# RWKV stage: decay split and cumulative product on the vector engine, with a separate buffer for the per-sequence values of the sample tile

A Trainium2 kernel in raw Bass, reviewed for correctness before it was run.

## The reference

~~~python
import math
import jax
import jax.numpy as jnp
from jax import lax
import numpy as np
D_MODEL = 1024
BATCH = 1
SEQ = 1024
DEPTH = 1
DEC_BATCH = 8
DEC_SEQ = 16
PAST_LEN = 256
CHUNK = 64
N_MEM = 256
D_MIX = D_MODEL
D_RWKV = D_MIX // 2
RWKV_HEAD = 64
RWKV_HEADS = D_RWKV // RWKV_HEAD
W_LORA = 64
A_LORA = 64
G_LORA = 128
C_RWKV = 3 * D_RWKV + W_LORA + A_LORA + G_LORA
D_DIFF = D_MIX - D_RWKV
DIFF_HEADS = 4
DIFF_V = D_DIFF // DIFF_HEADS
DIFF_QK = DIFF_V // 2
C_DIFF_QK = DIFF_HEADS * 2 * DIFF_QK
C_DIFF = 2 * C_DIFF_QK + D_DIFF
C_IN = C_RWKV + C_DIFF
MEM_HEADS = 4
MEM_HEAD = D_MODEL // MEM_HEADS
N_GROUPS = 4
EXPERTS_PER_GROUP = 8
N_EXPERTS = N_GROUPS * EXPERTS_PER_GROUP
TOP_K = 2
D_EXPERT = D_MODEL // 2
MOE_BLOCK = 128
Q_BLOCK = 128
DEEPNORM_ALPHA = (2.0 * DEPTH) ** 0.25
DEEPNORM_BETA = (8.0 * DEPTH) ** -0.25
LN_EPS = 1e-5
RMS_EPS = 1e-5
RWKV_GN_EPS = 64e-5
NEG_INF = -1e30
kernel_name = 'hybrid_rwkv7_diffattn_hmoe_stream'
def layer_norm(x, g, b):
    xf = x.astype(jnp.float32)
    mu = jnp.mean(xf, -1, keepdims=True)
    var = jnp.mean(jnp.square(xf - mu), -1, keepdims=True)
    y = (xf - mu) * lax.rsqrt(var + LN_EPS) * g.astype(jnp.float32) + b.astype(jnp.float32)
    return y.astype(x.dtype)
def alibi_slopes():
    return jnp.asarray(np.array([2.0 ** (-8.0 * (h + 1) / DIFF_HEADS) for h in range(DIFF_HEADS)], np.float32))
def rwkv_scan(state0, r, w, k, v, kk, a):
    def step(s, inp):
        r_t, w_t, k_t, v_t, kk_t, a_t = inp
        sa = jnp.einsum('bhvk,bhk->bhv', s, -kk_t)
        s = (s * w_t[:, :, None, :] + sa[..., None] * (kk_t * a_t)[:, :, None, :]
             + v_t[..., None] * k_t[:, :, None, :])
        return s, jnp.einsum('bhvk,bhk->bhv', s, r_t)
    xs = tuple(jnp.swapaxes(t, 0, 1) for t in (r, w, k, v, kk, a))
    s_final, o = lax.scan(step, state0, xs)
    return s_final, jnp.swapaxes(o, 0, 1)
def rwkv_branch(p_a, shift_prev, state0, lp):
    B, S, _ = p_a.shape
    f32 = jnp.float32
    p_prev = jnp.concatenate([shift_prev.astype(p_a.dtype), p_a[:, :-1]], axis=1)
    ps = p_a + (p_prev - p_a) * lp['rwkv_mu']
    r = ps[..., :D_RWKV]
    k = ps[..., D_RWKV:2 * D_RWKV]
    v = ps[..., 2 * D_RWKV:3 * D_RWKV]
    o0 = 3 * D_RWKV
    w_lo = ps[..., o0:o0 + W_LORA]
    a_lo = ps[..., o0 + W_LORA:o0 + W_LORA + A_LORA]
    g_lo = ps[..., o0 + W_LORA + A_LORA:]
    w_log = -jax.nn.softplus(-(lp['rwkv_w0'] + jnp.tanh(w_lo) @ lp['rwkv_w2'])) - 0.5
    decay = jnp.exp(-jnp.exp(w_log.astype(f32)))
    a = jax.nn.sigmoid(lp['rwkv_a0'] + a_lo @ lp['rwkv_a2'])
    g = jax.nn.sigmoid(g_lo) @ lp['rwkv_g2']
    kk = (k * lp['rwkv_k_k']).reshape(B, S, RWKV_HEADS, RWKV_HEAD).astype(f32)
    kk = kk / jnp.maximum(jnp.sqrt(jnp.sum(jnp.square(kk), -1, keepdims=True)), 1e-12)
    k = k * (1.0 + (a - 1.0) * lp['rwkv_k_a'])
    hd = lambda t: t.reshape(B, S, RWKV_HEADS, RWKV_HEAD).astype(f32)
    rh, kh, vh, ah, wh = hd(r), hd(k), hd(v), hd(a), hd(decay)
    state, o = rwkv_scan(state0.astype(f32), rh, wh, kh, vh, kk, ah)
    mu = jnp.mean(o, -1, keepdims=True)
    var = jnp.mean(jnp.square(o - mu), -1, keepdims=True)
    o = ((o - mu) * lax.rsqrt(var + RWKV_GN_EPS)).reshape(B, S, D_RWKV)
    o = o * lp['rwkv_ln_w'].astype(f32) + lp['rwkv_ln_b'].astype(f32)
    bonus = jnp.sum(rh * kh * lp['rwkv_r_k'].astype(f32), -1, keepdims=True) * vh
    o = (o + bonus.reshape(B, S, D_RWKV)) * g.astype(f32)
    return o.astype(p_a.dtype), state, p_a[:, -1:]
def split_diff(p_b):
    B, S, _ = p_b.shape
    q = p_b[..., :C_DIFF_QK].reshape(B, S, DIFF_HEADS, 2 * DIFF_QK)
    k = p_b[..., C_DIFF_QK:2 * C_DIFF_QK].reshape(B, S, DIFF_HEADS, 2 * DIFF_QK)
    v = p_b[..., 2 * C_DIFF_QK:].reshape(B, S, DIFF_HEADS, DIFF_V)
    t = lambda z: jnp.transpose(z, (0, 2, 1, 3))
    return t(q), t(k), t(v)
def diff_lambda(lq1, lk1, lq2, lk2, lam_init):
    f = lambda z: z.astype(jnp.float32)
    return jnp.exp(jnp.sum(f(lq1) * f(lk1))) - jnp.exp(jnp.sum(f(lq2) * f(lk2))) + lam_init
def diff_attend(q, k, v, q_pos, k_pos, lam):
    B, H, Q, _ = q.shape
    K = k.shape[2]
    qh = q.reshape(B, H, Q, 2, DIFF_QK)
    kh = k.reshape(B, H, K, 2, DIFF_QK)
    s = jnp.einsum('bhqcd,bhkcd->bhcqk', qh, kh).astype(jnp.float32) * (DIFF_QK ** -0.5)
    dist = jnp.abs(q_pos[:, None] - k_pos[None, :]).astype(jnp.float32)
    s = s - alibi_slopes()[None, :, None, None, None] * dist
    visible = (k_pos[None, :] // CHUNK) <= (q_pos[:, None] // CHUNK)
    s = jnp.where(visible, s, NEG_INF)
    pr = jax.nn.softmax(s, axis=-1)
    attn = pr[:, :, 0] - lam * pr[:, :, 1]
    return jnp.einsum('bhqk,bhkd->bhqd', attn.astype(v.dtype), v)
def diff_attend_prompt(q, k, v, lam):
    B, H, S, C = q.shape
    nb = S // Q_BLOCK
    pos = jnp.arange(S, dtype=jnp.int32)
    qb = jnp.moveaxis(q.reshape(B, H, nb, Q_BLOCK, C), 2, 0)
    pb = pos.reshape(nb, Q_BLOCK)
    out = lax.map(lambda z: diff_attend(z[0], k, v, z[1], pos, lam), (qb, pb))
    return jnp.moveaxis(out, 0, 2).reshape(B, H, S, DIFF_V)
def diff_output(o, subln, lam_init):
    B, H, S, _ = o.shape
    of = o.astype(jnp.float32)
    of = of * lax.rsqrt(jnp.mean(jnp.square(of), -1, keepdims=True) + RMS_EPS)
    of = of * subln.astype(jnp.float32) * (1.0 - lam_init)
    return jnp.transpose(of, (0, 2, 1, 3)).reshape(B, S, D_DIFF).astype(o.dtype)
def mem_attend(h, mk, mv, wq, wo):
    B, S, _ = h.shape
    q = (h @ wq).reshape(B, S, MEM_HEADS, MEM_HEAD)
    k = mk.reshape(B, -1, MEM_HEADS, MEM_HEAD).astype(q.dtype)
    v = mv.reshape(B, -1, MEM_HEADS, MEM_HEAD).astype(q.dtype)
    s = jnp.einsum('bqhd,bkhd->bhqk', q, k).astype(jnp.float32) * (MEM_HEAD ** -0.5)
    p = jax.nn.softmax(s, axis=-1).astype(v.dtype)
    o = jnp.einsum('bhqk,bkhd->bqhd', p, v).reshape(B, S, D_MODEL)
    return o @ wo
def moe_dispatch(xf, expert, gates, w1, w3, w2):
    T, D = xf.shape
    A = T * TOP_K
    e = expert.reshape(A)
    tok = jnp.arange(A, dtype=jnp.int32) // TOP_K
    order = jnp.argsort(e)
    e_s = e[order]
    counts = jnp.bincount(e, length=N_EXPERTS)
    padded = (counts + MOE_BLOCK - 1) // MOE_BLOCK * MOE_BLOCK
    starts = jnp.cumsum(counts) - counts
    pends = jnp.cumsum(padded)
    pstarts = pends - padded
    dest = pstarts[e_s] + (jnp.arange(A, dtype=jnp.int32) - starts[e_s])
    nblk = -(-A // MOE_BLOCK) + N_EXPERTS
    P = nblk * MOE_BLOCK
    slot_tok = jnp.full((P,), T, jnp.int32).at[dest].set(tok[order])
    slot_gate = jnp.zeros((P,), gates.dtype).at[dest].set(gates.reshape(A)[order])
    blk_start = jnp.arange(nblk, dtype=jnp.int32) * MOE_BLOCK
    blk_exp = jnp.minimum(jnp.searchsorted(pends, blk_start, side='right'), N_EXPERTS - 1)
    x_pad = jnp.concatenate([xf, jnp.zeros((1, D), xf.dtype)], axis=0)
    def run(z):
        tb, gb, eb = z
        xb = x_pad[tb]
        hb = jax.nn.silu(xb @ w1[eb]) * (xb @ w3[eb])
        return (hb @ w2[eb]) * gb[:, None]
    yb = lax.map(run, (slot_tok.reshape(nblk, MOE_BLOCK), slot_gate.reshape(nblk, MOE_BLOCK), blk_exp))
    y = jnp.zeros((T + 1, D), yb.dtype).at[slot_tok].add(yb.reshape(P, D))
    return y[:T]
def hier_moe(h, lp):
    B, S, D = h.shape
    T = B * S
    f32 = jnp.float32
    xf = h.reshape(T, D)
    g_logit = (xf @ lp['moe_w_group']).astype(f32) + lp['moe_b_group'].astype(f32)
    grp = jnp.argmax(g_logit, axis=-1).astype(jnp.int32)
    g_prob = jnp.take_along_axis(jax.nn.softmax(g_logit, -1), grp[:, None], axis=-1)
    e_logit = ((xf @ lp['moe_w_expert']).astype(f32) + lp['moe_b_expert'].astype(f32))
    e_logit = e_logit.reshape(T, N_GROUPS, EXPERTS_PER_GROUP)
    e_logit = jnp.take_along_axis(e_logit, grp[:, None, None], axis=1)[:, 0]
    top_val, top_idx = lax.top_k(e_logit, TOP_K)
    gates = g_prob * jax.nn.softmax(top_val, axis=-1)
    expert = grp[:, None] * EXPERTS_PER_GROUP + top_idx.astype(jnp.int32)
    y = moe_dispatch(xf, expert, gates.astype(h.dtype), lp['moe_w1'], lp['moe_w3'], lp['moe_w2'])
    return y.reshape(B, S, D)
def trunk_layer(x, shift_prev, rwkv_state0, past_k, past_v, mk, mv, lp, lam_init):
    B, S, _ = x.shape
    p = x @ lp['w_in']
    p_a, p_b = p[..., :C_RWKV], p[..., C_RWKV:]
    o_a, rwkv_state, shift_new = rwkv_branch(p_a, shift_prev, rwkv_state0, lp)
    q, k, v = split_diff(p_b)
    lam = diff_lambda(lp['diff_lq1'], lp['diff_lk1'], lp['diff_lq2'], lp['diff_lk2'], lam_init)
    if past_k is None:
        o_b = diff_attend_prompt(q, k, v, lam)
    else:
        P = past_k.shape[2]
        k_all = jnp.concatenate([past_k.astype(k.dtype), k], axis=2)
        v_all = jnp.concatenate([past_v.astype(v.dtype), v], axis=2)
        q_pos = P + jnp.arange(S, dtype=jnp.int32)
        k_pos = jnp.arange(P + S, dtype=jnp.int32)
        o_b = diff_attend(q, k_all, v_all, q_pos, k_pos, lam)
    mix = jnp.concatenate([o_a, diff_output(o_b, lp['diff_subln'], lam_init)], axis=-1) @ lp['w_out']
    h1 = layer_norm(DEEPNORM_ALPHA * x + mix, lp['ln1_g'], lp['ln1_b'])
    h2 = layer_norm(DEEPNORM_ALPHA * h1 + mem_attend(h1, mk, mv, lp['mem_wq'], lp['mem_wo']),
                    lp['ln2_g'], lp['ln2_b'])
    y = layer_norm(DEEPNORM_ALPHA * h2 + hier_moe(h2, lp), lp['ln3_g'], lp['ln3_b'])
    return y, k, v, rwkv_state, shift_new
def setup_inputs(seed: int = 0) -> dict:
    key = jax.random.key(seed)
    ks = jax.random.split(key, 44)
    f32 = jnp.float32
    L = DEPTH
    inv = D_MODEL ** -0.5
    def nrm(i, shape, scale=1.0):
        return jax.random.normal(ks[i], shape, f32) * scale
    def gain(i, shape, base=1.0):
        return base + 0.05 * jax.random.normal(ks[i], shape, f32)
    return {
        'x_prompt': nrm(0, (BATCH, SEQ, D_MODEL)),
        'x_sample': nrm(1, (DEC_BATCH, DEC_SEQ, D_MODEL)),
        'mem_prompt': nrm(2, (BATCH, N_MEM, D_MODEL)),
        'cache_diff_k': nrm(3, (L, DEC_BATCH, DIFF_HEADS, PAST_LEN, 2 * DIFF_QK)),
        'cache_diff_v': nrm(4, (L, DEC_BATCH, DIFF_HEADS, PAST_LEN, DIFF_V)),
        'cache_mem_k': nrm(5, (L, DEC_BATCH, N_MEM, D_MODEL)),
        'cache_mem_v': nrm(6, (L, DEC_BATCH, N_MEM, D_MODEL)),
        'state_rwkv': nrm(7, (L, DEC_BATCH, RWKV_HEADS, RWKV_HEAD, RWKV_HEAD), 0.5),
        'state_shift': nrm(8, (L, DEC_BATCH, 1, C_RWKV)),
        'w_in': nrm(9, (L, D_MODEL, C_IN), inv),
        'rwkv_mu': jax.random.uniform(ks[10], (L, C_RWKV), f32),
        'rwkv_w0': nrm(11, (L, D_RWKV), 0.5),
        'rwkv_w2': nrm(12, (L, W_LORA, D_RWKV), 0.5 * W_LORA ** -0.5),
        'rwkv_a0': nrm(13, (L, D_RWKV), 0.1),
        'rwkv_a2': nrm(14, (L, A_LORA, D_RWKV), A_LORA ** -0.5),
        'rwkv_g2': nrm(15, (L, G_LORA, D_RWKV), G_LORA ** -0.5),
        'rwkv_k_k': gain(16, (L, D_RWKV), 0.85),
        'rwkv_k_a': gain(17, (L, D_RWKV)),
        'rwkv_r_k': nrm(18, (L, RWKV_HEADS, RWKV_HEAD), 0.1),
        'rwkv_ln_w': gain(19, (L, D_RWKV)),
        'rwkv_ln_b': nrm(20, (L, D_RWKV), 0.02),
        'diff_lq1': nrm(21, (L, DIFF_QK), 0.1),
        'diff_lk1': nrm(22, (L, DIFF_QK), 0.1),
        'diff_lq2': nrm(23, (L, DIFF_QK), 0.1),
        'diff_lk2': nrm(24, (L, DIFF_QK), 0.1),
        'diff_subln': gain(25, (L, DIFF_V)),
        'w_out': nrm(26, (L, D_MIX, D_MODEL), D_MIX ** -0.5 * DEEPNORM_BETA),
        'ln1_g': gain(27, (L, D_MODEL)),
        'ln1_b': nrm(28, (L, D_MODEL), 0.02),
        'mem_wq': nrm(29, (L, D_MODEL, D_MODEL), inv),
        'mem_wk': nrm(30, (L, D_MODEL, D_MODEL), inv),
        'mem_wv': nrm(31, (L, D_MODEL, D_MODEL), inv),
        'mem_wo': nrm(32, (L, D_MODEL, D_MODEL), inv * DEEPNORM_BETA),
        'ln2_g': gain(33, (L, D_MODEL)),
        'ln2_b': nrm(34, (L, D_MODEL), 0.02),
        'moe_w_group': nrm(35, (L, D_MODEL, N_GROUPS), inv),
        'moe_b_group': nrm(36, (L, N_GROUPS), 0.01),
        'moe_w_expert': nrm(37, (L, D_MODEL, N_EXPERTS), inv),
        'moe_b_expert': nrm(38, (L, N_EXPERTS), 0.01),
        'moe_w1': nrm(39, (L, N_EXPERTS, D_MODEL, D_EXPERT), inv),
        'moe_w3': nrm(40, (L, N_EXPERTS, D_MODEL, D_EXPERT), inv),
        'moe_w2': nrm(41, (L, N_EXPERTS, D_EXPERT, D_MODEL), D_EXPERT ** -0.5 * DEEPNORM_BETA),
        'ln3_g': gain(42, (L, D_MODEL)),
        'ln3_b': nrm(43, (L, D_MODEL), 0.02),
    }
def reference(x_prompt, x_sample, mem_prompt, cache_diff_k, cache_diff_v, cache_mem_k, cache_mem_v,
              state_rwkv, state_shift, w_in, rwkv_mu, rwkv_w0, rwkv_w2, rwkv_a0, rwkv_a2, rwkv_g2,
              rwkv_k_k, rwkv_k_a, rwkv_r_k, rwkv_ln_w, rwkv_ln_b, diff_lq1, diff_lk1, diff_lq2, diff_lk2,
              diff_subln, w_out, ln1_g, ln1_b, mem_wq, mem_wk, mem_wv, mem_wo, ln2_g, ln2_b,
              moe_w_group, moe_b_group, moe_w_expert, moe_b_expert, moe_w1, moe_w3, moe_w2, ln3_g, ln3_b):
    B = x_prompt.shape[0]
    yp, ys = x_prompt, x_sample
    pk, pv, pmk, pmv, prw, psh = [], [], [], [], [], []
    sk, sv, srw, ssh = [], [], [], []
    for l in range(DEPTH):
        lp = {
            'w_in': w_in[l], 'rwkv_mu': rwkv_mu[l], 'rwkv_w0': rwkv_w0[l], 'rwkv_w2': rwkv_w2[l],
            'rwkv_a0': rwkv_a0[l], 'rwkv_a2': rwkv_a2[l], 'rwkv_g2': rwkv_g2[l], 'rwkv_k_k': rwkv_k_k[l],
            'rwkv_k_a': rwkv_k_a[l], 'rwkv_r_k': rwkv_r_k[l], 'rwkv_ln_w': rwkv_ln_w[l],
            'rwkv_ln_b': rwkv_ln_b[l], 'diff_lq1': diff_lq1[l], 'diff_lk1': diff_lk1[l],
            'diff_lq2': diff_lq2[l], 'diff_lk2': diff_lk2[l], 'diff_subln': diff_subln[l],
            'w_out': w_out[l], 'ln1_g': ln1_g[l], 'ln1_b': ln1_b[l], 'mem_wq': mem_wq[l],
            'mem_wo': mem_wo[l], 'ln2_g': ln2_g[l], 'ln2_b': ln2_b[l],
            'moe_w_group': moe_w_group[l], 'moe_b_group': moe_b_group[l],
            'moe_w_expert': moe_w_expert[l], 'moe_b_expert': moe_b_expert[l],
            'moe_w1': moe_w1[l], 'moe_w3': moe_w3[l], 'moe_w2': moe_w2[l],
            'ln3_g': ln3_g[l], 'ln3_b': ln3_b[l],
        }
        lam_init = 0.8 - 0.6 * math.exp(-0.3 * l)
        mk_p = mem_prompt @ mem_wk[l]
        mv_p = mem_prompt @ mem_wv[l]
        yp, k_p, v_p, st_p, sh_p = trunk_layer(
            yp, jnp.zeros((B, 1, C_RWKV), yp.dtype),
            jnp.zeros((B, RWKV_HEADS, RWKV_HEAD, RWKV_HEAD), jnp.float32),
            None, None, mk_p, mv_p, lp, lam_init)
        ys, k_s, v_s, st_s, sh_s = trunk_layer(
            ys, state_shift[l], state_rwkv[l], cache_diff_k[l], cache_diff_v[l],
            cache_mem_k[l], cache_mem_v[l], lp, lam_init)
        pk.append(k_p)
        pv.append(v_p)
        pmk.append(mk_p)
        pmv.append(mv_p)
        prw.append(st_p)
        psh.append(sh_p)
        sk.append(k_s)
        sv.append(v_s)
        srw.append(st_s)
        ssh.append(sh_s)
    return (yp, ys, jnp.stack(pk), jnp.stack(pv), jnp.stack(pmk), jnp.stack(pmv), jnp.stack(prw),
            jnp.stack(psh), jnp.stack(sk), jnp.stack(sv), jnp.stack(srw), jnp.stack(ssh))
_drawn_inputs = setup_inputs
def setup_inputs(seed=0):
    import zlib
    import numpy as np
    out = dict(_drawn_inputs(seed))
    spreads = {}
    factors = {'rwkv_k_k': 23.865,
     'rwkv_ln_w': 4.047,
     'rwkv_ln_b': 17.51,
     'diff_lq1': 4.305,
     'diff_lk1': 6.132,
     'diff_subln': 3.151,
     'moe_b_group': 5.871,
     'moe_b_expert': 20.352,
     'ln3_b': 2.84}
    for name, (base, spread) in spreads.items():
        noise = np.random.default_rng([zlib.crc32(name.encode()), seed]).standard_normal(out[name].shape)
        drawn = base * np.exp(spread * noise) if base else spread * noise
        out[name] = jnp.asarray(drawn.astype(out[name].dtype))
    for name, factor in factors.items():
        out[name] = (out[name] * factor).astype(out[name].dtype)
    return out
~~~

## The kernel before

This version passed the check below.

Parts that the change does not touch are left out, as marked.

~~~python
from contextlib import ExitStack
import concourse.bass as bass
from concourse import mybir
F32 = mybir.dt.float32
I32 = mybir.dt.int32
ALU = mybir.AluOpType
ACT = mybir.ActivationFunctionType
AX = mybir.AxisListType
ds = bass.ds
P = 128
D = 1024
KT = D // P
SEQ = 1024
PT = SEQ // P
DB, DS = 8, 16
T = SEQ + DB * DS
NT = T // P
CHUNK = 64
HEADS = 4
QK = 64
C_RWKV = 1792
D_RWKV = 512
C_IN = 3328
PAST = 256
N_MEM = 256
NEG = -1e30
LAM_INIT = 0.2
ALPHA = 2.0 ** 0.25
LN_EPS = 1e-5
HALF = 512
# ... lines 31 to 74 left out
def attention_heads(nc, xT, mixT, ident, fixed, io):
    c = ExitStack()
    with c:
        def sb(name, shape, dt=F32):
            return c.enter_context(nc.sbuf_tensor(name, shape, dt))
        sems = []
        def sem(name):
            sems.append(c.enter_context(nc.semaphore(name)))
# ... lines 83 to 90 left out
        S = sb("scores", [P, 2, 2, SEQ])
# ... lines 92 to 104 left out
        psS = c.enter_context(nc.psum_tensor("psS", [P, 2, SEQ], F32))
        psT = c.enter_context(nc.psum_tensor("psT", [P, 2, HALF], F32))
        psO = c.enter_context(nc.psum_tensor("psO", [P, HALF], F32))
# ... lines 108 to 118 left out
        NPROJ = 12
        JOBS = NPROJ + sum(groups) + 3
        first_job = [NPROJ + sum(groups[:u]) for u in range(10)]
        CH = T // 3
        block = c.enter_context(nc.Block())
        @block.sync
        def _(sp):
            sp.nop().then_inc(kv_out, 16)
            sp.dma_start(sub[:], io["subln"]).then_inc(consts_in, 16)
            for n, name in enumerate(("diff_lq1", "diff_lk1", "diff_lq2", "diff_lk2")):
                sp.dma_start(lqk[:, n, :], io[name].broadcast_to([P, QK])).then_inc(consts_in, 16)
            with sp.Fori(0, HEADS) as h:
                sp.wait_ge(proj_done, 1 + h)
# ... lines 132 to 162 left out
        def _(dve):
# ... lines 164 to 199 left out
            SETUP = chained[0]
            CHAIN = 10 * 2 + 10 * 3 + 3
# ... lines 202 to 248 left out
        def _(act):
# ... lines 250 to 252 left out
            with act.Fori(0, HEADS) as h:
# ... lines 254 to 294 left out
                dst = mixT[:, ds(4 + h, 1), SEQ:T].rearrange("p o (b i) -> p (o b) i", i=DS)
                nc.scalar.activation(dst, src, ACT.Copy, scale=sub[:, 0:1]).then_inc(pj_evac, 1)
                assert job[0] == JOBS
        @block.tensor
# ... lines 299 to 389 left out
RH = 8
NB = C_RWKV // P
XW = 1 + SEQ + DB * (DS + 1)
TW = DB * (DS + 1)
DECAY = 0.6065306597126334
def rwkv_projection(nc, xT, pool_dmas, pa_d, io):
    with ExitStack() as c:
        def sb(name, shape, dt=F32):
            return c.enter_context(nc.sbuf_tensor(name, shape, dt))
        sems = []
        def sem(name):
            sems.append(c.enter_context(nc.semaphore(name)))
# ... lines 402 to 406 left out
        ps = c.enter_context(nc.psum_tensor("ps_proj", [P, 6, HALF], F32))
# ... lines 408 to 411 left out
        GROUPS = [(0, HALF), (HALF, HALF), (SEQ, P)]
# ... lines 413 to 435 left out
        def _(act):
            act.nop().then_inc(row_ready, 1)
            act.wait_ge(s_in, 16)
            with act.Fori(0, NB // 2) as i:
                for b in range(2):
                    act.wait_ge(row_out, 16 + 32 * i)
                    for q, (c0, n) in enumerate(GROUPS):
# ... lines 443 to 445 left out
                        else:
                            dst = row[:, b, 1 + SEQ:XW].rearrange("p (b i) -> p b i", i=DS + 1)
                            src = ps[:, 3 * b + q, 0:n].rearrange("p (b i) -> p b i", i=DS)
                            nc.scalar.copy(dst[:, :, 1:DS + 1], src).then_inc(copied, 1)
                            nc.scalar.copy(last[:, ds(2 * i + b, 1), 1:DB + 1].rearrange("p o b -> p (o b)"),
                                           src[:, :, DS - 1])
                            nc.scalar.copy(dst[:, :, 0],
                                           shift[:, ds(2 * i + b, 1), :].rearrange("p o b -> p (o b)"))
# ... lines 454 to 468 left out
def rwkv(nc, mixT, ident, fixed, pa_d, io):
    with ExitStack() as c:
        def sb(name, shape, dt=F32):
            return c.enter_context(nc.sbuf_tensor(name, shape, dt))
        sems = []
        def sem(name):
            sems.append(c.enter_context(nc.semaphore(name)))
# ... lines 476 to 479 left out
        g2 = sb("g2", [P, D_RWKV])
        lnw = sb("gn_w", [P, D_RWKV])
        lnb = sb("gn_b", [P, D_RWKV])
        pair1, hone, i64, cmask, lmask, notfirst, oneseq, colseq = (fixed[n] for n in (
            "pair1", "hone", "i64", "cmask", "lmask", "notfirst", "oneseq", "colseq"))
        x = sb("pa_tile", [P, NB, TW])
        sh = sb("shifted", [P, NB, P])
        low = sb("lora_in", [P, 2, 2, P])
        dec = sb("decay", [P, HALF])
        going = sb("decay_inside_chunk", [P, HALF])
        rate = sb("rate", [P, HALF])
        kk = sb("kk", [P, HALF])
        t1 = sb("scratch_1", [P, HALF])
        t2 = sb("scratch_2", [P, HALF])
        W = sb("decay_product", [P, 2, HALF])
        beta = sb("beta", [P, 2, 4, P])
        kap = sb("kappa", [P, 2, 4, P])
        kr = sb("khat_rho", [P, 2, 4, 2, P])
        rk = sb("bonus_products", [P, 2, HALF])
        bt = sb("beta_tok", [P, 2, RH, 64])
        kt = sb("kappa_tok", [P, 2, RH, 64])
        kv = sb("khat_tok_and_mv", [P, 2, RH, 2, 64])
        vt = sb("v_tok_rwkv", [P, 2, RH, 64])
        pg = sb("minus_p_g", [P, RH, 2, 64])
        G = sb("grams", [P, 2, 4, 4, P])
        N = sb("level_n", [P, 2, 2, 4, P])
        XT = sb("x_transposed", [P, 2, 4, P])
        X = sb("x_inverse", [P, 2, 4, P])
        Y = sb("y_level", [P, 2, 4, P])
        QT = sb("q_transposed", [P, 4, P])
        AB = sb("a_b", [P, 2, 2, 2, 2, 64])
        St = sb("state", [P, 2, 4, 64])
        ABs = kr[:, 1].rearrange("p g z t -> p (g z t)").rearrange("p (z b k) -> p z b k", z=2, b=DB)
        Qs = kv[:, 1].rearrange("p h z k -> p (h z k)").rearrange("p (b t) -> p b t", b=DB)
        ex = [v.rearrange("p (b k) -> p b k", b=DB) for v in (
            beta[:, 1].rearrange("p g t -> p (g t)"), kap[:, 1].rearrange("p g t -> p (g t)"), going[:])]
        Ss = sb("state_sample", [P, 4, DB, 64])
        So = sb("state_sample_new", [P, 4, DB, 64])
        o = sb("o_rwkv", [P, RH, 64])
        o2 = sb("o_scratch", [P, RH, 64])
        gn = sb("gn_stats", [P, 5, RH])
        ps = c.enter_context(nc.psum_tensor("ps_rwkv", [P, 8, HALF], F32))
        cin, masks, x_got = sem("rwkv_consts_in"), sem("masks_made"), sem("pa_tile_in")
        x_used, fch, vch, tch = sem("pa_tile_used"), sem("dve_chain_front"), sem("dve_chain_solve"), sem("dve_chain_tail")
        mixed, lora_in, lora_out, lora_used = sem("shift_mixed"), sem("lora_in_ready"), sem("lora_out_ready"), sem(
            "lora_out_used")
        rk_ready, parted = sem("bonus_products_ready"), sem("decays_parted")
        sig, decays, kk_sq, nrm = sem("sigmoids"), sem("decays_ready"), sem("kk_squares"), sem("norms_summed")
        nrm_root, gn_var, gn_root = sem("norms_rooted"), sem("gn_var"), sem("gn_root")
        ch_ready, tr, tr_copied = sem("channel_values_ready"), sem("turned"), sem("turned_copied")
        def of_group(name):
            return [sem(f"{name}_{g}") for g in range(2)]
        gram, gram_used, lev = of_group("gram_ready"), of_group("gram_masked"), of_group("level_masked")
        x0, nx, y_ready = of_group("x0_ready"), of_group("n_x_product"), of_group("y_ready")
        x_mm, x_c = of_group("x_product"), of_group("x_copied")
        mv, mv_c, pgd, pg_c = of_group("mv_ready"), of_group("mv_copied"), of_group("pg_ready"), of_group("pg_copied")
# ... lines 536 to 542 left out
        CONSTS = 16 * 12
        MASKS = 1
        def bc(vec, n):
            return vec.rearrange("p (g o) -> p g o", o=1).broadcast_to([P, vec.shape[1], n])
        def g4(ap):
            return ap.rearrange("p (g t) -> p g t", g=4)
        def flat(ap):
            return ap.rearrange("p a b -> p (a b)")
        def last_level(sample):
            return 3 if sample else 5
        def first(t):
            return isinstance(t, int) and t == 0
        def after_is_sample(t):
            return int(isinstance(t, int) and t == PT - 1)
        def levels_before(t):
            return 6 * t
        def each_tile(eng, front, solve, tail):
            front(0, 0, 0)
            solve(0, 0, 0)
# ... lines 562 to 568 left out
        def _(sp):
# ... lines 570 to 574 left out
            sp.dma_start(g2[:], io["g2"]).then_inc(cin, 16)
            sp.dma_start(lnw[:], io["rwkv_ln_w"].broadcast_to([P, D_RWKV])).then_inc(cin, 16)
            sp.dma_start(lnb[:], io["rwkv_ln_b"].broadcast_to([P, D_RWKV])).then_inc(cin, 16)
            sp.dma_start(Ss[:], io["state"]).then_inc(cin, 16)
            with sp.Fori(0, PT) as t:
# ... lines 580 to 591 left out
        def _(pool):
            nc.gpsimd.memset(St[:, 0, :, :], 0.0).then_inc(masks, 1)
            def levels(t, u, sample):
                for l in range(last_level(sample) + 1):
                    for g in range(2):
                        if l == 0:
                            pool.wait_ge(gram_used[g], 4 * t + 4)
                        elif l == 2:
                            pool.wait_ge(x0[g], t + 1)
                        elif l > 2:
                            pool.wait_ge(nx[g], 5 * t + l - 2)
                        nc.gpsimd.tensor_tensor(N[:, g, l % 2, :, :], G[:, g, :, 0, :],
                                                lmask[:, l:l + 1, :].broadcast_to([P, 4, P]),
                                                ALU.mult).then_inc(lev[g], 1)
                if not sample:
                    part_decays(t + 1, after_is_sample(t))
            def part_decays(t, sample):
                pool.wait_ge(decays, t + 1)
                nc.gpsimd.tensor_tensor(going[:], dec[:], notfirst[sample][:], ALU.mult).then_inc(parted, 1)
                pool.wait_ge(parted, 2 * t + 1)
                nc.gpsimd.tensor_tensor(dec[:], dec[:], going[:], ALU.subtract).then_inc(parted, 1)
            each_tile(pool, lambda t, u, s: part_decays(t, s), levels, lambda t, u: None)
        FCH, VCH, TCH = 20, 2, 11
        @block.vector
        def _(dve):
            def chain(signal, before):
                at = [0]
                def link(ins):
                    at[0] += 1
                    ins.then_inc(signal, 1)
                    dve.wait_ge(signal, before + at[0])
                return link
            def shift(t, sample):
                link = chain(fch, 1 + FCH * t)
                if sample:
                    xv = x[:].rearrange("p c (b i) -> p c b i", i=DS + 1)
# ... lines 628 to 633 left out
                if sample:
                    for n in range(NB):
                        ins = nc.vector.tensor_tensor(shv[:, n], prev[:, n], cur[:, n], ALU.subtract)
                else:
                    ins = nc.vector.tensor_tensor(shv, prev, cur, ALU.subtract)
                link(ins)
                link(nc.vector.tensor_tensor(sh[:], sh[:], bc(mu[:], P), ALU.mult))
# ... lines 641 to 648 left out
            def lora_sums(t):
                link = chain(fch, 1 + FCH * t + 3)
                dve.wait_ge(lora_out, t + 1)
                nc.vector.tensor_tensor(g4(dec[:]), g4(ps[:, 3, :]), bc(vecs[:, 0, :], P), ALU.add)
                link(nc.vector.tensor_tensor(g4(rate[:]), g4(ps[:, 7, :]), bc(vecs[:, 1, :], P), ALU.add))
                dve.nop().then_inc(lora_used, 1)
                link(nc.vector.tensor_tensor(g4(kk[:]), sh[:, 4:8, :], bc(vecs[:, 2, :], P), ALU.mult))
                link(nc.vector.tensor_tensor(t1[:], kk[:], kk[:], ALU.mult))
                dve.nop().then_inc(kk_sq, 1)
            def keys(t):
                link = chain(fch, 1 + FCH * t + 6)
                k = sh[:, 4:8, :]
                dve.wait_ge(nrm_root, t + 1)
                link(nc.vector.tensor_scalar(t2[:], t2[:], 1e-12, None, ALU.max))
                link(nc.vector.reciprocal(t2[:], t2[:]))
                link(nc.vector.tensor_tensor(kk[:], kk[:], t2[:], ALU.mult))
                dve.wait_ge(sig, t + 1)
                link(nc.vector.tensor_tensor(g4(t1[:]), g4(rate[:]), bc(vecs[:, 3, :], P), ALU.mult))
                link(nc.vector.tensor_tensor(g4(t1[:]), g4(t1[:]), bc(vecs[:, 5, :], P), ALU.add))
                link(nc.vector.tensor_tensor(k, k, g4(t1[:]), ALU.mult))
            def channel_values(t, u, sample):
                link = chain(fch, 1 + FCH * t + 12)
                r, k = sh[:, 0:4, :], sh[:, 4:8, :]
                size = DS if sample else CHUNK
                dve.wait_ge(parted, 2 * t + 2)
                link(nc.vector.tensor_tensor_scan(W[:, u, :], going[:], dec[:], 0.0, ALU.mult, ALU.add))
                link(nc.vector.reciprocal(t2[:], W[:, u, :]))
                krv = kr[:, u, :, 0, :]
                nc.vector.tensor_tensor(kr[:, u, :, 1, :], r, g4(W[:, u, :]), ALU.mult)
                link(nc.vector.tensor_tensor(krv[:, :, 1:P], g4(kk[:])[:, :, 1:P], g4(W[:, u, :])[:, :, 0:P - 1],
                                             ALU.mult))
                for n in range(4):
                    ins = nc.vector.tensor_copy(krv[:, n, :].rearrange("p (b i) -> p b i", i=size)[:, :, 0],
                                                g4(kk[:])[:, n, :].rearrange("p (b i) -> p b i", i=size)[:, :, 0])
                link(ins)
                link(nc.vector.tensor_tensor(kk[:], kk[:], rate[:], ALU.mult))
                nc.vector.tensor_tensor(beta[:, u], g4(kk[:]), g4(t2[:]), ALU.mult)
                link(nc.vector.tensor_tensor(kap[:, u], k, g4(t2[:]), ALU.mult))
                dve.nop().then_inc(ch_ready, 1)
            def bonus_products(t, u):
                link = chain(fch, 1 + FCH * t + 18)
                link(nc.vector.tensor_tensor(g4(rk[:, u, :]), sh[:, 0:4, :], sh[:, 4:8, :], ALU.mult))
                link(nc.vector.tensor_tensor(g4(rk[:, u, :]), g4(rk[:, u, :]), bc(vecs[:, 4, :], P), ALU.mult))
                dve.nop().then_inc(rk_ready, 1)
            def tail(t, u):
                link = chain(tch, TCH * t)
                for g in range(2):
                    dve.wait_ge(o_copied[g], t + 1)
                bh = lambda s: s.rearrange("p (h o) -> p h o", o=1).broadcast_to([P, RH, 64])
                link(nc.vector.tensor_reduce(gn[:, 0, :], o[:], AX.X, ALU.add))
                link(nc.vector.tensor_scalar(gn[:, 1, :], gn[:, 0, :], 1.0 / 64, None, ALU.mult))
                link(nc.vector.tensor_tensor(o[:], o[:], bh(gn[:, 1, :]), ALU.subtract))
                link(nc.vector.tensor_tensor(o2[:], o[:], o[:], ALU.mult))
                link(nc.vector.tensor_reduce(gn[:, 2, :], o2[:], AX.X, ALU.add))
# ... lines 703 to 706 left out
                link(nc.vector.tensor_tensor(o[:], o[:], bh(gn[:, 4, :]), ALU.mult))
                link(nc.vector.tensor_tensor(flat(o[:]), flat(o[:]), lnw[:], ALU.mult))
                dve.wait_ge(gate, t + 1)
                nc.vector.tensor_tensor(flat(o[:]), flat(o[:]), lnb[:], ALU.add)
                link(nc.vector.tensor_tensor(o2[:], vt[:, u], bh(ps[:, 3, 0:RH]), ALU.mult))
                link(nc.vector.tensor_tensor(o[:], o[:], o2[:], ALU.add))
                nc.vector.tensor_tensor(flat(o[:]), flat(o[:]), ps[:, 7, :], ALU.mult).then_inc(o_fin, 1)
            idb = ident[:].rearrange("p (o t) -> p o t", o=1).broadcast_to([P, 4, P])
            def level(t, l):
                for g in range(2):
                    dve.wait_ge(nx[g], 5 * t + l)
                    nc.vector.tensor_tensor(Y[:, g], g4(ps[:, 4 * g, :]), idb, ALU.add).then_inc(y_ready[g], 1)
            def solve(t, u, sample):
                link = chain(vch, VCH * t)
                for g in range(2):
                    for h in range(4):
# ... lines 723 to 733 left out
                if not sample:
                    shift(t + 1, after_is_sample(t))
                level(t, 3)
                if not sample:
# ... lines 738 to 740 left out
                    level(t, 5)
                    channel_values(t + 1, 1 - u, after_is_sample(t))
                for g in range(2):
                    dve.wait_ge(qab[g], t + 1)
# ... lines 745 to 747 left out
                    if not sample:
                        Wc = g4(W[:, u, :])[:, 2 * g:2 * g + 2, :].rearrange("p g (c i) -> p g c i", i=CHUNK)
                        Wc = Wc[:, :, :, CHUNK - 1:CHUNK]
                        for cc in range(2):
                            nc.vector.tensor_tensor(
                                AB[:, g, 0, :, cc, :], ps[:, 4 * g + cc, 0:P].rearrange("p (g k) -> p g k", k=64),
                                i64[:].rearrange("p (o k) -> p o k", o=1).broadcast_to([P, 2, 64]), ALU.add)
                            ins = nc.vector.tensor_tensor(
                                AB[:, g, 1, :, cc, :], ps[:, 4 * g + cc, P:2 * P].rearrange("p (g k) -> p g k", k=64),
                                Wc[:, :, cc, :].broadcast_to([P, 2, 64]), ALU.mult)
                    link(ins)
                    dve.nop().then_inc(qab_used[g], 1)
# ... lines 760 to 772 left out
                else:
                    link = chain(vch, VCH * t + 2)
                    for q in range(4):
                        g, n = q // 2, q % 2
                        link(nc.vector.tensor_tensor(Qs, QT[:, q:q + 1, :].broadcast_to([P, DB, P]), colseq[:],
                                                     ALU.mult))
                        dve.nop().then_inc(exq, 1)
                        for hf in range(2):
                            h = 2 * q + hf
                            if h:
                                dve.wait_ge(ab_mm, h)
                            seq = oneseq[:].rearrange("p (b o) -> p b o", o=1).broadcast_to([P, DB, 64])
                            for z, src in enumerate((bt[:, u, h:h + 1, :], vt[:, u, h:h + 1, :], pg[:, h, 1:2, :])):
                                ins = nc.vector.tensor_tensor(ex[z], src.broadcast_to([P, DB, 64]), seq,
                                                              ALU.mult)
                            ins.then_inc(exv, 1)
                        dve.wait_ge(ab_mm, 2 * q + 2)
                        Wc = W[:, u, P * q:P * q + P].rearrange("p (b i) -> p b i", i=DS)[:, :, DS - 1:DS]
                        nc.vector.tensor_tensor(ABs[:, 0], ps[:, 4 * g, :].rearrange("p (b k) -> p b k", k=64),
                                                i64[:].rearrange("p (o k) -> p o k", o=1).broadcast_to([P, DB, 64]),
                                                ALU.add)
                        nc.vector.tensor_tensor(ABs[:, 1], ps[:, 4 * g + 1, :].rearrange("p (b k) -> p b k", k=64),
                                                Wc.broadcast_to([P, DB, 64]), ALU.mult).then_inc(ab_used, 1)
                        dve.wait_ge(st_mm[g], 2 * t + n + 1)
                        link(nc.vector.tensor_tensor(So[:, q, :, :], ps[:, 4 * g + 2, :].rearrange(
                            "p (b k) -> p b k", k=64), Wc.broadcast_to([P, DB, 64]), ALU.mult))
                        nc.vector.tensor_tensor(So[:, q, :, :], So[:, q, :, :], ABs[:, 1],
                                                ALU.add).then_inc(st_new[g], 1)
# ... lines 801 to 807 left out
            dve.wait_ge(cin, CONSTS)
            nc.vector.tensor_scalar(vecs[:, 5, :], vecs[:, 3, :], -1.0, 1.0, ALU.mult, ALU.add).then_inc(fch, 1)
            dve.wait_ge(fch, 1)
            dve.wait_ge(masks, MASKS)
            each_tile(dve, front, solve, tail)
        @block.scalar
        def _(act):
# ... lines 815 to 819 left out
            def rates(t):
                act.wait_ge(lora_used, t + 1)
                nc.scalar.activation(rate[:], rate[:], ACT.Sigmoid)
                nc.scalar.activation(dec[:], dec[:], ACT.Sigmoid).then_inc(sig, 1)
                act.wait_ge(sig, t + 1)
                nc.scalar.activation(dec[:], dec[:], ACT.Exp, scale=-DECAY).then_inc(decays, 1)
            def token_values(t, u):
                for n, d in enumerate((bt[:, u], kt[:, u], kv[:, u, :, 0, :], vt[:, u])):
                    act.wait_ge(tr, 1 + 4 * t + n + 1)
                    nc.scalar.copy(d, ps[:, (7, 3)[n % 2], :].rearrange("p (h k) -> p h k", k=64)).then_inc(
# ... lines 830 to 898 left out
        def _(pe):
# ... lines 900 to 910 left out
            def norms(t):
                pe.wait_ge(kk_sq, t + 1)
                nc.tensor.matmul(ps[:, 3, :], pair1[:], t1[:], start=True, stop=True).then_inc(nrm, 1)
            def turns(t, u):
                pe.wait_ge(ch_ready, t + 1)
# ... lines 916 to 922 left out
            def bonus_and_gate(t, u):
                pe.wait_ge(rk_ready, t + 1)
                for q in range(4):
                    nc.tensor.matmul(ps[:, 3, 2 * q:2 * q + 2], rk[:, u, P * q:P * q + P], hone[:], start=True,
# ... lines 927 to 952 left out
            def solve(t, u, sample):
# ... lines 954 to 995 left out
                for g in range(2):
# ... lines 997 to 1001 left out
                    if not sample:
                        for h in range(4):
                            hh, n, hf = 4 * g + h, h // 2, slice(64 * (h % 2), 64 * (h % 2) + 64)
                            for cc in range(2):
# ... lines 1006 to 1011 left out
                                mm = nc.tensor.matmul(ps[hf, 4 * g + cc, b0], bt[rows, u, hh, :],
                                                      pg[rows, hh, 1, :], start=False, stop=True)
                    mm.then_inc(qab[g], 1)
                if not sample:
                    turns(t + 1, 1 - u)
                if not sample:
# ... lines 1018 to 1025 left out
                    for g in range(2):
                        pe.wait_ge(st_new[g], 2 * t + 1)
                        pe.nop().then_inc(state_seen, 1)
                        for h in range(4):
                            hh, n, hf = 4 * g + h, h // 2, slice(64 * (h % 2), 64 * (h % 2) + 64)
                            col = slice(64 * n, 64 * n + 64)
                            oc = ps[:, 4 * g + h % 2, col]
                            nc.tensor.matmul(oc, G[:, g, h, 3, :], vt[:, u, hh, :], start=True, stop=False)
                            nc.tensor.matmul(oc, G[:, g, h, 1, :], pg[:, hh, 1, :], start=False, stop=True)
                            for cc in range(2):
                                rows = slice(64 * cc, 64 * cc + 64)
                                mm = nc.tensor.matmul(ps[rows, 4 * g + h % 2, col], QT[hf, 2 * g + n, rows],
                                                      St[hf, cc, 2 * g + n, :], start=False, stop=True,
                                                      skip_group_check=True)
                        mm.then_inc(o_mm[g], 1)
# ... lines 1041 to 1046 left out
                else:
                    for q in range(4):
# ... lines 1049 to 1051 left out
                        for hf in range(2):
                            hh = 2 * q + hf
                            h = hh % 4
                            rows = slice(64 * hf, 64 * hf + 64)
                            oc = ps[:, 3 + 4 * hf, 64 * q:64 * q + 64]
                            nc.tensor.matmul(oc, G[:, g, h, 3, :], vt[:, u, hh, :], start=True, stop=False)
                            nc.tensor.matmul(oc, G[:, g, h, 1, :], pg[:, hh, 1, :], start=False, stop=False)
                            for b in range(DB):
                                mm = nc.tensor.matmul(oc, Qs[rows, b, :], Ss[rows, q, b, :], start=False,
                                                      stop=b == DB - 1)
                            if h == 3:
                                mm.then_inc(o_mm[g], 1)
                            pe.wait_ge(exv, hh + 1)
                            b0, b1 = ps[rows, 4 * g, :], ps[rows, 4 * g + 1, :]
                            nc.tensor.matmul(b0, pg[:, hh, 0, :], flat(ex[0]), start=True, stop=True)
                            nc.tensor.matmul(b1, kt[:, u, hh, :], flat(ex[1]), start=True, stop=False)
                            nc.tensor.matmul(b1, bt[:, u, hh, :], flat(ex[2]), start=False,
                                             stop=True).then_inc(ab_mm, 1)
                        pe.wait_ge(ab_used, q + 1)
                        for b in range(DB):
                            for hf in range(2):
                                rows = slice(64 * hf, 64 * hf + 64)
                                mm = nc.tensor.matmul(ps[rows, 4 * g + 2, 64 * b:64 * b + 64], ABs[rows, 0, b, :],
                                                      Ss[rows, q, b, :], start=True, stop=True)
                        mm.then_inc(st_mm[g], 1)
                        pe.wait_ge(st_new[g], 2 * PT + q % 2 + 1)
# ... lines 1078 to 1088 left out
            pe.wait_ge(masks, MASKS)
            each_tile(pe, front, solve, tail)
    return sems
FFN = 512
EXPERTS = 32
GROUPS4 = 4
PER_GROUP = EXPERTS // GROUPS4
MAX_BLOCKS = 2 * T // P + EXPERTS
SLOTS = MAX_BLOCKS * P
LOGITS = GROUPS4 + EXPERTS
MH = 4
MSCALE = 1.0 / 16.0
def mix_and_norm(nc, mixT, wq, wo, h1_d, io):
    with ExitStack() as c:
        def sb(name, shape, dt=F32):
            return c.enter_context(nc.sbuf_tensor(name, shape, dt))
        def sem(name):
            return c.enter_context(nc.semaphore(name))
# ... lines 1107 to 1113 left out
        ps = c.enter_context(nc.psum_tensor("ps_mix", [P, 3, D], F32))
# ... lines 1115 to 1123 left out
        def _(sp):
            for u in range(3):
                sp.nop().then_inc(stored[u], 16)
            sp.dma_start(w[:], io["w_out"]).then_inc(w_got, 16)
            sp.dma_start(g[:], io["ln1_g"].broadcast_to([P, D])).then_inc(cin, 16)
            sp.dma_start(b[:], io["ln1_b"].broadcast_to([P, D])).then_inc(cin, 16)
            for u in range(3):
                sp.dma_start(x[:, u, :], io["x"][P * u:P * u + P, :]).then_inc(x_got[u], 16)
# ... lines 1132 to 1208 left out
def memory_and_router(nc, ident, L, wq, wo, mixT, h1_d, h2_d, io):
    with ExitStack() as c:
        def sb(name, shape, dt=F32):
            return c.enter_context(nc.sbuf_tensor(name, shape, dt))
        def sem(name):
            return c.enter_context(nc.semaphore(name))
        BUFS, VBUFS = 4, 2
# ... lines 1216 to 1221 left out
        S = sb("mem_probs", [P, 2 * D])
        PT_ = sb("mem_probs_T", [P, 16, P])
# ... lines 1224 to 1231 left out
        pT = c.enter_context(nc.psum_tensor("pT", [P, D], F32))
        pM = c.enter_context(nc.psum_tensor("pM", [P, D], F32))
        pS = c.enter_context(nc.psum_tensor("pS", [P, 2 * D], F32))
        kv_done, kv_copied, kv_out = sem("mem_product"), sem("mem_copied"), sem("mem_stored")
        kv_in, w_in_, wo_in = sem("mem_weights_in"), sem("attention_weights_in"), sem("wo_in")
        with nc.Block() as block:
            @block.sync
            def _(sp):
                for k in range(4):
                    sp.dma_start(S[:, 512 * k:512 * k + 512].rearrange("p (a t) -> p a t", a=2),
                                 io["memT"][:, 2 * k:2 * k + 2, :]).then_inc(kv_in, 16)
                sp.dma_start(g[:], io["ln2_g"].broadcast_to([P, D])).then_inc(w_in_, 16)
                sp.dma_start(b[:], io["ln2_b"].broadcast_to([P, D])).then_inc(w_in_, 16)
                sp.dma_start(wr[:, :, 0:GROUPS4], io["w_group"]).then_inc(w_in_, 16)
                sp.dma_start(wr[:, :, GROUPS4:LOGITS], io["w_expert"]).then_inc(w_in_, 16)
# ... lines 1247 to 1299 left out
        VCH = 8
        def first(t):
            return isinstance(t, int) and t == 0
        def each_tile(eng, front, attend, router):
            front(0, 0)
            attend(0, 0, 0)
# ... lines 1306 to 1453 left out
        def _(act):
            def copy_T(dst, src):
                for n in range(2):
                    ins = nc.scalar.copy(dst[:, 4 * n:4 * n + 4, 0:P],
# ... lines 1458 to 1492 left out
        def _(dve):
# ... lines 1494 to 1497 left out
            def attend(t, u, sample):
                at = [0]
                def link(ins):
                    at[0] += 1
                    ins.then_inc(ch, 1)
                    dve.wait_ge(ch, VCH * t + at[0])
                parts = DB if sample else MH
                w = N_MEM * parts
# ... lines 1506 to 1539 left out
def route(nc, L, rt, pool_dmas, io):
    with ExitStack() as c:
        def sb(name, shape, dt=F32):
            return c.enter_context(nc.sbuf_tensor(name, shape, dt))
        def sem(name):
            return c.enter_context(nc.semaphore(name))
# ... lines 1546 to 1562 left out
        pr = c.enter_context(nc.psum_tensor("ps_rank", [P, HALF], F32))
        pc = c.enter_context(nc.psum_tensor("ps_count", [P, HALF], F32))
# ... lines 1565 to 1569 left out
        W = MAX_BLOCKS + 2
        @block.sync
        def _(sp):
            sp.dma_start(bias[:, 0:4], io["b_group"].broadcast_to([P, 4])).then_inc(b_in, 16)
            sp.dma_start(bias[:, 4:LOGITS], io["b_expert"].broadcast_to([P, EXPERTS])).then_inc(b_in, 16)
            sp.wait_ge(fills, 3)
            sp.dma_start(io["slots"].rearrange("(b p) z -> p b z", p=P), fill[:]).then_inc(filled, 16)
# ... lines 1577 to 1598 left out
        def _(pe):
# ... lines 1600 to 1602 left out
            nc.tensor.matmul(pr[:, 0:NT * EXPERTS], upper[:], flat, start=True, stop=True)
            nc.tensor.matmul(pc[:, 0:NT * EXPERTS], ones[:], flat, start=True, stop=True).then_inc(ranks, 1)
        @block.scalar
        def _(act):
            act.wait_ge(ex_in, 1)
            nc.scalar.activation(gt[:], gt[:], ACT.Exp)
            nc.scalar.activation(s[:, 5, :], s[:, 5, :], ACT.Exp).then_inc(ex, 1)
        @block.vector
        def _(dve):
# ... lines 1612 to 1616 left out
            V = nc.vector
# ... lines 1618 to 1649 left out
            dve.nop().then_inc(hots, 1)
            dve.wait_ge(ex, 1)
            link(V.tensor_reduce(s[:, 6, :], gt[:], AX.X, ALU.add))
            link(V.tensor_scalar(s[:, 7, :], s[:, 5, :], 1.0, None, ALU.add))
# ... lines 1654 to 1689 left out
def experts(nc, ident, rt, pool_dmas, h2_d, y_d, io):
    with ExitStack() as c:
        def sb(name, shape, dt=F32):
            return c.enter_context(nc.sbuf_tensor(name, shape, dt))
        def sem(name):
            return c.enter_context(nc.semaphore(name))
# ... lines 1696 to 1702 left out
        pT = c.enter_context(nc.psum_tensor("pT2", [P, 2, HALF], F32))
        pH = c.enter_context(nc.psum_tensor("pH", [P, 2, 2, HALF], F32))
        pY = c.enter_context(nc.psum_tensor("pY", [P, 2, HALF], F32))
# ... lines 1706 to 1844 left out
def combine(nc, h2_d, y_d, io):
    with ExitStack() as c:
        def sb(name, shape, dt=F32):
            return c.enter_context(nc.sbuf_tensor(name, shape, dt))
        def sem(name):
            return c.enter_context(nc.semaphore(name))
# ... lines 1851 to 1863 left out
        def _(sp):
            for u in range(3):
                sp.nop().then_inc(stored[u], 16)
            sp.dma_start(g[:], io["ln3_g"].broadcast_to([P, D])).then_inc(cin, 16)
            sp.dma_start(b[:], io["ln3_b"].broadcast_to([P, D])).then_inc(cin, 16)
            with sp.Fori(0, 3) as i:
                for u in range(3):
# ... lines 1871 to 1879 left out
        LINKS = 18
# ... lines 1881 to 1923 left out
def setup(nc, xT, ident, io):
    with nc.semaphore("x_in") as x_in, nc.semaphore("zeroed") as zeroed, nc.semaphore("ident_made") as made:
# ... lines 1926 to 1945 left out
def program(nc, io):
    with ExitStack() as c:
        ident = c.enter_context(nc.sbuf_tensor("ident", [P, P], F32))
        L = c.enter_context(nc.sbuf_tensor("router_logits", [P, NT, LOGITS], F32))
        rt = {
            "slot": c.enter_context(nc.sbuf_tensor("choice_slots", [P, 2, NT], I32)),
            "block_expert": c.enter_context(nc.sbuf_tensor("block_expert", [P, MAX_BLOCKS + 2], I32)),
            "pairs": c.enter_context(nc.sbuf_tensor("block_pairs", [P, 1], I32)),
        }
        pool_dmas = {n: c.enter_context(nc.semaphore(n)) for n in (
            "w_even_in", "w_odd_in", "shift_loaded", "slots_scattered", "rows_in_0", "rows_in_1",
            "outputs_scattered_0", "outputs_scattered_1")}
        with ExitStack() as first_half:
            def sb(name, shape):
                return first_half.enter_context(nc.sbuf_tensor(name, shape, F32))
# ... lines 1961 to 1971 left out
            with nc.sbuf_tensor("xT", [P, KT, T], F32) as xT:
# ... lines 1973 to 1977 left out
            wq, wo = (first_half.enter_context(nc.sbuf_tensor(n, [P, KT, D], F32)) for n in ("mem_wq", "mem_wo"))
# ... lines 1979 to 1983 left out
def kernel(**inputs):
# ... lines 1985 to 1990 left out
    def give(name, array):
        array = np.ascontiguousarray(array)
        arrays["in_" + name] = array
        io[name] = nc.dram_tensor("in_" + name, array.shape, mybir.dt.from_np(array.dtype), kind="ExternalInput").ap()
        return io[name]
    def take(name, shape):
        io[name] = nc.dram_tensor(name, shape, F32, kind="ExternalOutput").ap()
# ... lines 1998 to 2018 left out
    io["pa"] = nc.dram_tensor("pa_rows", (P, NB, XW), F32, kind="Internal").ap()
# ... lines 2020 to 2035 left out
    io["h1"] = nc.dram_tensor("h1_rows", (T, D), F32, kind="Internal").ap()
    io["h2"] = nc.dram_tensor("h2_rows_and_zero", (T + 1, D), F32, kind="Internal").ap()
    io["y_rows"] = nc.dram_tensor("y_rows", (2 * T + SLOTS + 2 * P, D), F32, kind="Internal").ap()
    io["slots"] = nc.dram_tensor("slots", (SLOTS + 2 * P, 3), I32, kind="Internal").ap()
# ... lines 2040 to 2062 left out
~~~

## The change

The split of the decay into a part that continues inside a chunk and a part that starts one moves from GpSimd to the vector engine, directly before the scan that consumes both parts. The idle scratch `t1` holds the continuing part, so `going` and the `parted` handshake go away and in each tile GpSimd keeps only the level masks. The sample tile's three per-sequence operands get their own tensor `ex` instead of lying over `beta[:, 1]`, `kap[:, 1]` and `going`. The vector chain grows by two links per tile.

~~~diff
--- before.py
+++ after.py
@@ -485,9 +485,8 @@
         x = sb("pa_tile", [P, NB, TW])
         sh = sb("shifted", [P, NB, P])
         low = sb("lora_in", [P, 2, 2, P])
         dec = sb("decay", [P, HALF])
-        going = sb("decay_inside_chunk", [P, HALF])
         rate = sb("rate", [P, HALF])
         kk = sb("kk", [P, HALF])
         t1 = sb("scratch_1", [P, HALF])
         t2 = sb("scratch_2", [P, HALF])
@@ -510,10 +509,9 @@
         AB = sb("a_b", [P, 2, 2, 2, 2, 64])
         St = sb("state", [P, 2, 4, 64])
         ABs = kr[:, 1].rearrange("p g z t -> p (g z t)").rearrange("p (z b k) -> p z b k", z=2, b=DB)
         Qs = kv[:, 1].rearrange("p h z k -> p (h z k)").rearrange("p (b t) -> p b t", b=DB)
-        ex = [v.rearrange("p (b k) -> p b k", b=DB) for v in (
-            beta[:, 1].rearrange("p g t -> p (g t)"), kap[:, 1].rearrange("p g t -> p (g t)"), going[:])]
+        ex = sb("values_by_sequence", [P, 3, DB, 64])
         Ss = sb("state_sample", [P, 4, DB, 64])
         So = sb("state_sample_new", [P, 4, DB, 64])
         o = sb("o_rwkv", [P, RH, 64])
         o2 = sb("o_scratch", [P, RH, 64])
@@ -522,9 +520,9 @@
         cin, masks, x_got = sem("rwkv_consts_in"), sem("masks_made"), sem("pa_tile_in")
         x_used, fch, vch, tch = sem("pa_tile_used"), sem("dve_chain_front"), sem("dve_chain_solve"), sem("dve_chain_tail")
         mixed, lora_in, lora_out, lora_used = sem("shift_mixed"), sem("lora_in_ready"), sem("lora_out_ready"), sem(
             "lora_out_used")
-        rk_ready, parted = sem("bonus_products_ready"), sem("decays_parted")
+        rk_ready = sem("bonus_products_ready")
         sig, decays, kk_sq, nrm = sem("sigmoids"), sem("decays_ready"), sem("kk_squares"), sem("norms_summed")
         nrm_root, gn_var, gn_root = sem("norms_rooted"), sem("gn_var"), sem("gn_root")
         ch_ready, tr, tr_copied = sem("channel_values_ready"), sem("turned"), sem("turned_copied")
         def of_group(name):
@@ -602,17 +600,10 @@
                             pool.wait_ge(nx[g], 5 * t + l - 2)
                         nc.gpsimd.tensor_tensor(N[:, g, l % 2, :, :], G[:, g, :, 0, :],
                                                 lmask[:, l:l + 1, :].broadcast_to([P, 4, P]),
                                                 ALU.mult).then_inc(lev[g], 1)
-                if not sample:
-                    part_decays(t + 1, after_is_sample(t))
-            def part_decays(t, sample):
-                pool.wait_ge(decays, t + 1)
-                nc.gpsimd.tensor_tensor(going[:], dec[:], notfirst[sample][:], ALU.mult).then_inc(parted, 1)
-                pool.wait_ge(parted, 2 * t + 1)
-                nc.gpsimd.tensor_tensor(dec[:], dec[:], going[:], ALU.subtract).then_inc(parted, 1)
-            each_tile(pool, lambda t, u, s: part_decays(t, s), levels, lambda t, u: None)
-        FCH, VCH, TCH = 20, 2, 11
+            each_tile(pool, lambda t, u, s: None, levels, lambda t, u: None)
+        FCH, VCH, TCH = 22, 2, 11
         @block.vector
         def _(dve):
             def chain(signal, before):
                 at = [0]
@@ -669,10 +660,12 @@
             def channel_values(t, u, sample):
                 link = chain(fch, 1 + FCH * t + 12)
                 r, k = sh[:, 0:4, :], sh[:, 4:8, :]
                 size = DS if sample else CHUNK
-                dve.wait_ge(parted, 2 * t + 2)
-                link(nc.vector.tensor_tensor_scan(W[:, u, :], going[:], dec[:], 0.0, ALU.mult, ALU.add))
+                dve.wait_ge(decays, t + 1)
+                link(nc.vector.tensor_tensor(t1[:], dec[:], notfirst[sample][:], ALU.mult))
+                link(nc.vector.tensor_tensor(dec[:], dec[:], t1[:], ALU.subtract))
+                link(nc.vector.tensor_tensor_scan(W[:, u, :], t1[:], dec[:], 0.0, ALU.mult, ALU.add))
                 link(nc.vector.reciprocal(t2[:], W[:, u, :]))
                 krv = kr[:, u, :, 0, :]
                 nc.vector.tensor_tensor(kr[:, u, :, 1, :], r, g4(W[:, u, :]), ALU.mult)
                 link(nc.vector.tensor_tensor(krv[:, :, 1:P], g4(kk[:])[:, :, 1:P], g4(W[:, u, :])[:, :, 0:P - 1],
@@ -685,9 +678,9 @@
                 nc.vector.tensor_tensor(beta[:, u], g4(kk[:]), g4(t2[:]), ALU.mult)
                 link(nc.vector.tensor_tensor(kap[:, u], k, g4(t2[:]), ALU.mult))
                 dve.nop().then_inc(ch_ready, 1)
             def bonus_products(t, u):
-                link = chain(fch, 1 + FCH * t + 18)
+                link = chain(fch, 1 + FCH * t + 20)
                 link(nc.vector.tensor_tensor(g4(rk[:, u, :]), sh[:, 0:4, :], sh[:, 4:8, :], ALU.mult))
                 link(nc.vector.tensor_tensor(g4(rk[:, u, :]), g4(rk[:, u, :]), bc(vecs[:, 4, :], P), ALU.mult))
                 dve.nop().then_inc(rk_ready, 1)
             def tail(t, u):
@@ -782,9 +775,9 @@
                             if h:
                                 dve.wait_ge(ab_mm, h)
                             seq = oneseq[:].rearrange("p (b o) -> p b o", o=1).broadcast_to([P, DB, 64])
                             for z, src in enumerate((bt[:, u, h:h + 1, :], vt[:, u, h:h + 1, :], pg[:, h, 1:2, :])):
-                                ins = nc.vector.tensor_tensor(ex[z], src.broadcast_to([P, DB, 64]), seq,
+                                ins = nc.vector.tensor_tensor(ex[:, z, :, :], src.broadcast_to([P, DB, 64]), seq,
                                                               ALU.mult)
                             ins.then_inc(exv, 1)
                         dve.wait_ge(ab_mm, 2 * q + 2)
                         Wc = W[:, u, P * q:P * q + P].rearrange("p (b i) -> p b i", i=DS)[:, :, DS - 1:DS]
@@ -1062,11 +1055,11 @@
                             if h == 3:
                                 mm.then_inc(o_mm[g], 1)
                             pe.wait_ge(exv, hh + 1)
                             b0, b1 = ps[rows, 4 * g, :], ps[rows, 4 * g + 1, :]
-                            nc.tensor.matmul(b0, pg[:, hh, 0, :], flat(ex[0]), start=True, stop=True)
-                            nc.tensor.matmul(b1, kt[:, u, hh, :], flat(ex[1]), start=True, stop=False)
-                            nc.tensor.matmul(b1, bt[:, u, hh, :], flat(ex[2]), start=False,
+                            nc.tensor.matmul(b0, pg[:, hh, 0, :], flat(ex[:, 0]), start=True, stop=True)
+                            nc.tensor.matmul(b1, kt[:, u, hh, :], flat(ex[:, 1]), start=True, stop=False)
+                            nc.tensor.matmul(b1, bt[:, u, hh, :], flat(ex[:, 2]), start=False,
                                              stop=True).then_inc(ab_mm, 1)
                         pe.wait_ge(ab_used, q + 1)
                         for b in range(DB):
                             for hf in range(2):
~~~

## The check

The check is the build for the chip, then a run in the instruction-level simulator with its race detector on. The run must end, and the outputs must be finite and agree with the reference within bounds. The ways it can end:

A. it passes
B. a data race: two accesses to the same memory (SBUF, PSUM or DRAM) that nothing orders, a PSUM bank conflict among them
C. a semaphore race: a wait that different increments can meet, or an increment or clear that is not ordered with a wait and can change what the wait sees
D. deadlock or hang: instructions wait on each other for ever, whether the build finds the cycle, the simulator stops, or the run times out
E. NaN or inf turns up in an output or on the way
F. wrong values: finite, but they differ from the reference by more than the check allows
G. a read of memory that was never written or still holds another tile's data, or an access out of bounds
H. the build refuses the kernel: no space, an operand or instruction that the hardware rules do not allow, or a check of the builder such as low-precision accumulation
I. the chip stops the program with an error

## The review, before the run

**SBUF space.** This is the place that deserves the least trust. `going` frees 2 KiB per partition and `ex = sb("values_by_sequence", [P, 3, DB, 64])` takes 3·8·64·4 = 6 KiB, a net 4 KiB more.
- The visible RWKV tensors before the change sum to about 146.6 KiB: `G` 16, `kr`, `kv`, `N`, `Ss` and `So` 8 each, `x` 7.4, `sh` 7, and the rest.
- `mixT` adds 36 if it is [P, KT, T], and the program-level tensors add about 2.
- The fixed masks add perhaps 12 to 16, and the undisplayed small weights 2 to 4.
- The total is then roughly 199 to 205 KiB before and 203 to 209 after.
- The Trainium skill's SBUF page gives about 208 KiB usable on trn2. It probably fits, but the displayed lines do not prove it.

**Chain counts on `fch`.**
- The start value is 1, from the `vecs[:, 5, :]` instruction.
- Per tile: shift 3 (the next part starts at offset 3), `lora_sums` 3, `keys` 6.
- `channel_values` now has eight links: product, subtract, scan, reciprocal, shifted product, copies, `kk*rate`, `kap`. It covers offsets 12 to 20.
- `bonus_products` starts at `1 + FCH * t + 20` and adds 2, giving 22, which matches `FCH, VCH, TCH = 22, 2, 11`.
- No wait overshoots or can be met early. `vch` and `tch` are unchanged.

**`dec`.**
- ACT writes it and signals `decays` once per tile with the Exp. DVE now waits `dve.wait_ge(decays, t + 1)` directly, where GpSimd used to.
- The product, the in-place subtract and the scan are each wrapped in `link`, so every read follows a completed write.
- The next overwrite is `lora_sums(t+1)` on DVE, after the linked scan. ACT rewrites it only after `lora_used`.

**`t1`.**
- PE reads it in `norms` as `kk*kk`. DVE does not touch it again until `keys`, which waits `nrm_root` first.
- The last use in `keys` is the linked `k` product, so the new write in `channel_values` follows a finished read.
- The next write is in `lora_sums(t+1)`, after the scan.

**Ordering lost with `parted`.** DVE formerly also waited for all of GpSimd's `levels(t)` through this semaphore. What that could protect is `G` and `N`.
- GpSimd's reads of `G` finish before `lev[g]`. PE consumes those levels before `qab[g]`, and DVE waits for `qab` before `solve(t+1)` rewrites `G`.
- `N` slot reuse in the next tile waits `gram_used[g]` at `4 * (t + 1) + 4`. DVE can raise that only after `level(t, 5)` waited `nx` at `5 * t + 5`.
- Both orders survive without `parted`.

**`ex`.**
- DVE writes all three planes and signals `exv` on the last. PE waits `exv >= hh + 1`.
- Reuse waits `ab_mm >= h`, and PE raises `ab_mm` once per head after its third product.
- `flat(ex[:, z])` is [P, 512], the same shape as before, and every element is written before it is read.
- Removing the alias removes hazards on `beta[:, 1]` and `kap[:, 1]`; it adds none.

**GpSimd program.** The lambda for the front returns `None`, and `levels` keeps its waits. DVE already depended on `decays` through GpSimd, so the direct wait adds no new cycle.

**Values.** `t1 = dec*notfirst` and `dec - t1` are the same fp32 split. The scan `state*t1 + dec` restarts at each chunk head. `notfirst[sample]` is indexed by an int: `after_is_sample` yields 1 only for the tile after `PT - 1`. The engine change introduces no dtype or partition difference.

**Leftover names.** Every displayed use of `going`, `parted` and `part_decays` is gone.

A 0.87, B 0.03, C 0.01, D 0.015, E 0.005, F 0.015, G 0.005, H 0.045, I 0.005.

Forecast: A.

## The result

The version passed the check.

## Which parts matter

Each of these was run through the same check:

- the change without its part at lines 786 to 1068 (from `ins = nc.vector.tensor_tensor(ex[z], src.broadcast_to([P, DB, 64]), se`) of the kernel before: was refused by the build ("AssertionError: tensor_tensor partition size mismatch: AP[0] has 3 partitions, AP[1] has 128 partitions /   line 606, in rwkv: @block.vector /   line 805, in _: each_tile(dve, front, solve, tail)")

## Why

**The chain counts are re-based consistently.** `fch` starts at 1. Per tile, shift fills offsets 0 to 3, as `lora_sums` starts at `1 + FCH * t + 3`. `lora_sums` has three links and `keys` six, which reaches 12. `channel_values` now has eight links instead of six, which reaches 20. `bonus_products` starts at `1 + FCH * t + 20` and adds two, giving 22, equal to `FCH, VCH, TCH = 22, 2, 11`. Had `FCH` stayed at 20, waits in later tiles would have been satisfied before their own instruction finished. Had the offset stayed at 18, the same would hold inside `bonus_products`, where the second product reads `rk` from the first. Neither slip was run.

**The split is ordered link by link.** `dve.wait_ge(decays, t + 1)` covers the Exp that ACT writes into `dec`. The product, the in-place subtract and the scan are each wrapped in `link`, so each waits for the one before. ACT rewrites `dec` only after `act.wait_ge(lora_used, t + 1)`, which DVE raises in the next tile's `lora_sums`, after the linked scan. An unlinked subtract would have let the scan read `dec` without a wait; not run.

**`t1` is free when it is borrowed.** PE reads it in `norms` as the squares of `kk`. `keys` waits `dve.wait_ge(nrm_root, t + 1)` before reusing it, and its last read there, the product into `k`, is linked. The next writer in the lines shown is `lora_sums` of the following tile, after the scan. Had `t1` still held a live value, the scan input would have overwritten it.

**`ex` has one writer, one reader and a two-way handshake.** DVE signals `exv` on the last plane. PE waits `pe.wait_ge(exv, hh + 1)`, and DVE waits `dve.wait_ge(ab_mm, h)` before writing the next head's values. PE raises `ab_mm` after its third product. These lines are as before; only the storage moved.

**The index sites had to follow the new shape.** `ex` was a Python list, so `ex[z]` chose a view of [P, 8, 64]. It is now a tensor whose first dimension is the partition, so `ex[z]` picks a partition and leaves a leading 3. The run without lines 786 to 1068 was refused with "tensor_tensor partition size mismatch: AP[0] has 3 partitions, AP[1] has 128 partitions". That run left out the vector write and the PE reads together. It therefore shows that the set is needed, and it stopped at the vector instruction, so it does not show what the PE sites alone would do.

**The lost `parted` ordering.** DVE formerly waited, through `parted`, for all of GpSimd's level masks of the tile. The pass agrees with the remaining path through `lev`, PE and `qab`, but several links of that path stand in lines left out. That the race detector found nothing is the evidence here.

**Space.** The build placed a net 4 KiB more per partition. How much is left over is not shown.

## On a chip

The simulator pass does not show timing on silicon, and no chip run is shown. The Trainium skill's page on the SBUF says a VectorE instruction with two SBUF inputs contends with a GpSimd instruction that reads SBUF; the split now runs as two such instructions on the vector engine, but by that page such contention costs time and not correctness.

## The review in hindsight

The forecast was right. The deciding step was counting the links of each part against its base: "`bonus_products` starts at `1 + FCH * t + 20` and adds 2, giving 22". With the borrowed `t1` traced from `norms` through `keys` to the scan, that closed two faults that this change could have brought in.

It named SBUF space as the place of least trust, estimated 203 to 209 KiB against about 208, and said that the displayed lines do not prove the fit. The build settled that.

One step is thinner than it reads. In "Ordering lost with `parted`" it states that PE consumes the level masks before `qab[g]` and that DVE raises `gram_used` only after `level(t, 5)`. Those steps stand partly in lines left out, so they are inferences written as facts. It also checked the shape of `flat(ex[:, z])` but did not say why the old `ex[z]` could not stay, which is what the part-run shows.

## What to carry to other kernels

When a list of views becomes one tensor, check every index site: the first index now selects a partition. Here the build stopped at the vector write that was left behind; whether it would refuse the other sites was not run. When links are added to a counted semaphore chain, recount every base after them and the per-tile stride. When a handshake is removed, list everything it ordered besides its named purpose, and find the remaining wait for each. Before borrowing a scratch buffer, check that its last reader on every engine is ordered before the new write, and that its next writer is ordered after the borrower's last read.
